# A change to a kernel

A Trainium2 kernel in Tile. Each change is traced through the code before it is run; then its result is given, and at the end why.

## The inputs

From the reference program:

~~~python
D_MODEL = 1024
BATCH = 1
SEQ = 512
DEPTH = 2
GRID_W = 64
CTX_LEN = 256
N_MIXERS = 2
NORM_EPS = 1e-6
FFN_HIDDEN = -(-8 * D_MODEL // (3 * 256)) * 256
LRU_WIDTH = D_MODEL
LRU_BLOCK = 256
LRU_BLOCKS = LRU_WIDTH // LRU_BLOCK
CONV_W = 4
CONV_LEFT = 1
RG_C = 8.0
MLA_HEADS = 8
Q_LORA = 384
KV_LORA = 256
QK_NOPE = 128
QK_ROPE = 64
V_HEAD = 128
SM_SCALE = (QK_NOPE + QK_ROPE) ** -0.5
Q_BLOCK = 128
ROPE_THETA = 10000.0
kernel_name = 'hybrid_rglru_mla_prefix_dit'
_drawn_inputs = setup_inputs
def setup_inputs(seed: int = 0) -> dict:
    key = jax.random.key(seed)
    ks = jax.random.split(key, 24)
    f32 = jnp.float32
    n_lru = (DEPTH + 1) // 2
    n_mla = DEPTH // 2
    r = LRU_WIDTH
    def nrm(k, shape, fan_in):
        return jax.random.normal(k, shape, f32) * fan_in ** -0.5
    def gain(k, shape):
        return 1.0 + 0.05 * jax.random.normal(k, shape, f32)
    a0 = jax.random.uniform(ks[14], (n_lru, 2, r), f32, 0.9, 0.999)
    s = a0 ** (1.0 / RG_C)
    lam = jnp.log(s) - jnp.log1p(-s)
    return {
        'x': jax.random.normal(ks[0], (BATCH, SEQ, D_MODEL), f32),
        'c': jax.random.normal(ks[1], (BATCH, D_MODEL), f32),
        'ctx': jax.random.normal(ks[2], (BATCH, CTX_LEN, D_MODEL), f32),
        'c_ctx': jax.random.normal(ks[3], (D_MODEL,), f32),
        'ada_w': nrm(ks[4], (DEPTH, D_MODEL, 6 * D_MODEL), D_MODEL),
        'ada_b': 0.01 * jax.random.normal(ks[5], (DEPTH, 6 * D_MODEL), f32),
        'norm_mix_g': gain(ks[6], (DEPTH, D_MODEL)),
        'norm_ffn_g': gain(ks[7], (DEPTH, D_MODEL)),
        'ffn_w_in': nrm(ks[8], (DEPTH, D_MODEL, 2 * FFN_HIDDEN), D_MODEL),
        'ffn_w_out': nrm(ks[9], (DEPTH, FFN_HIDDEN, D_MODEL), FFN_HIDDEN),
        'lru_w_in': nrm(ks[10], (n_lru, D_MODEL, 2 * r), D_MODEL),
        'lru_conv_w': nrm(ks[11], (n_lru, CONV_W, r), CONV_W),
        'lru_conv_b': 0.01 * jax.random.normal(ks[12], (n_lru, r), f32),
        'lru_gate_w': nrm(ks[13], (n_lru, 2, 2, LRU_BLOCKS, LRU_BLOCK, LRU_BLOCK), LRU_BLOCK),
        'lru_gate_b': 0.01 * jax.random.normal(ks[15], (n_lru, 2, 2, r), f32),
        'lru_lambda': lam,
        'lru_w_out': nrm(ks[16], (n_lru, r, D_MODEL), r),
        'mla_w_in': nrm(ks[17], (n_mla, D_MODEL, Q_LORA + KV_LORA + QK_ROPE), D_MODEL),
        'mla_q_norm_g': gain(ks[18], (n_mla, Q_LORA)),
        'mla_kv_norm_g': gain(ks[19], (n_mla, KV_LORA)),
        'mla_w_uq': nrm(ks[20], (n_mla, Q_LORA, MLA_HEADS * (QK_NOPE + QK_ROPE)), Q_LORA),
        'mla_w_ukv': nrm(ks[21], (n_mla, KV_LORA, MLA_HEADS * (QK_NOPE + V_HEAD)), KV_LORA),
        'mla_w_o': nrm(ks[22], (n_mla, MLA_HEADS * V_HEAD, D_MODEL), MLA_HEADS * V_HEAD),
        'final_norm_g': gain(ks[23], (D_MODEL,)),
    }
def setup_inputs(seed=0):
    import zlib
    import numpy as np
    out = dict(_drawn_inputs(seed))
    spreads = {}
    factors = {'norm_ffn_g': 2.865,
     'lru_conv_b': 2.921,
     'lru_gate_b': 8.0,
     'mla_q_norm_g': 8.0,
     'mla_kv_norm_g': 8.0}
    for name, (base, spread) in spreads.items():
        noise = np.random.default_rng([zlib.crc32(name.encode()), seed]).standard_normal(out[name].shape)
        drawn = base * np.exp(spread * noise) if base else spread * noise
        out[name] = jnp.asarray(drawn.astype(out[name].dtype))
    for name, factor in factors.items():
        out[name] = (out[name] * factor).astype(out[name].dtype)
    return out
~~~

## The kernel

This version passes the check below. Parts that the changes do not touch are left out, as marked.

~~~python
import math
from contextlib import ExitStack
import concourse.bass as bass
import concourse.tile as tile
from concourse import mybir
from concourse.masks import make_identity
from concourse._compat import with_exitstack
F32 = mybir.dt.float32
F32R = mybir.dt.float32r
AF = mybir.ActivationFunctionType
ALU = mybir.AluOpType
AX = mybir.AxisListType
P = 128
D = 1024
KT = D // P
SEQ = 512
CTX = 256
T = SEQ + CTX
NT = T // P
HID = 2816
EPS = 1e-6
HEADS = 8
NOPE = 128
ROPE = 64
SM_SCALE = (NOPE + ROPE) ** -0.5
LAT = slice(0, SEQ)
CTXS = slice(SEQ, T)
PARTS = (LAT, CTXS)
NB_W = 4
NB_RAW = 2
NB_ADA = 2
ENTRY_AT = (12, 6)
class Stream:
    def __init__(self, nc, raw_pool, w_pool):
        self.nc, self.raw_pool, self.w_pool = nc, raw_pool, w_pool
        self.loads, self.units = [], []
        self.loaded = self.split = self.base = 0
        self.raw, self.tiles, self.freed, self.pending = {}, {}, set(), []
        self.hold = 0
        self.low_engine = nc.gpsimd
    def load(self, cols, emit):
        self.loads.append([cols, emit, 0])
        return len(self.loads) - 1
    def unit(self, load, n, pieces):
        self.units.append((load, n, pieces))
        self.loads[load][2] += 1
        return len(self.units) - 1
    def fill(self):
        while self.loaded < min(len(self.loads), self.hold, min(self.raw, default=self.loaded) + NB_RAW):
            cols, emit, _ = self.loads[self.loaded]
            t = self.raw_pool.tile([P, 2048], F32, name=f"raw{self.loaded}", tag="raw")
            emit(t)
            self.raw[self.loaded] = t
            self.loaded += 1
    def advance(self, limit=1 << 30):
        nc = self.nc
        self.flush()
        while self.split < min(len(self.units), self.base + NB_W, limit):
# ... lines 59 to 61 left out
            hi = self.w_pool.tile([P, 1024], F32R, name=f"wh{i}", tag="wh")
            lo = self.w_pool.tile([P, 1024], F32R, name=f"wl{i}", tag="wl")
# ... lines 64 to 70 left out
    def _low(self, i):
        load, n, pieces = self.units[i]
        raw, (hi, lo) = self.raw[load], self.tiles[i]
        for dst, src in pieces:
            self.low_engine.tensor_tensor(dst(lo), src(raw), dst(hi).bitcast(F32), op=ALU.subtract)
        self.loads[load][2] -= 1
        if self.loads[load][2] == 0:
            del self.raw[load]
            self.fill()
    def flush(self):
        while self.pending:
            self._low(self.pending.pop(0))
    def get(self, i):
        if i in self.pending:
            self.flush()
        return self.tiles[i]
    def done(self, i):
        self.freed.add(i)
        while self.base in self.freed:
            self.freed.discard(self.base)
            del self.tiles[self.base]
            self.base += 1
        self.advance()
@with_exitstack
def kernel_body(ctx, tc, x, c, ctx_in, c_ctx, ada_w, ada_b, norm_mix_g, norm_ffn_g, ffn_w_in,
# ... lines 96 to 100 left out
    const = ctx.enter_context(tc.tile_pool(name="const", bufs=1))
    raw_pool = ctx.enter_context(tc.tile_pool(name="raw", bufs=NB_RAW))
    w_pool = ctx.enter_context(tc.tile_pool(name="w", bufs=NB_W))
    big = ctx.enter_context(tc.tile_pool(name="big", bufs=1))
    tmp = ctx.enter_context(tc.tile_pool(name="tmp", bufs=2))
    hstack, adastack = ExitStack(), ExitStack()
    hpool = hstack.enter_context(tc.tile_pool(name="h0", bufs=1, side="right"))
    hh = hpool.tile([P, KT, T], F32R, name="hh0")
    hl = hpool.tile([P, KT, T], F32R, name="hl0")
    ada_pool = adastack.enter_context(tc.tile_pool(name="ada", bufs=NB_ADA, side="right"))
    psm = ctx.enter_context(tc.tile_pool(name="psm", bufs=3, space=bass.MemoryType.PSUM))
    psa = ctx.enter_context(tc.tile_pool(name="psa", bufs=1, space=bass.MemoryType.PSUM))
    psx = ctx.enter_context(tc.tile_pool(name="psx", bufs=1, space=bass.MemoryType.PSUM))
    def ps_main(name):
        return psm.tile([P, 1024], F32, name=name, tag="main")
    def ps_aux(name):
        return psx.tile([P, 512], F32, name=name, tag="aux")
    ident = const.tile([P, P], F32, name="ident")
    make_identity(nc, ident)
    ones = const.tile([P, P], F32, name="ones")
# ... lines 121 to 123 left out
    xpool = xload.enter_context(tc.tile_pool(name="xload", bufs=1))
    rows_c = xpool.tile([16, P], F32, name="rows_c")
    rows_b = xpool.tile([P, P], F32, name="rows_b")
    rows_d = xpool.tile([101, P], F32, name="rows_d")
    nc.sync.dma_start(rows_c[0:8, :], c.rearrange("o (k p) -> (o k) p", p=P))
    nc.scalar.dma_start(rows_c[8:16, :], c_ctx.rearrange("(k p) -> k p", p=P))
    xtok = xpool.tile([P, NT, D], F32, name="xtok")
# ... lines 131 to 134 left out
    NQ, QK = 4, 2
    ada0_tiles = {}
    def ada0_load(q):
        for kq in range(KT // QK):
            t = xpool.tile([P, QK, 2, 256], F32, name=f"ada0_{q}_{kq}", tag="ada0", bufs=8)
            for ch in range(2):
                c0 = ch * D + q * 256
                nc.sync.dma_start(t[:, :, ch, :], ada_w[0, kq * QK * P:(kq + 1) * QK * P, c0:c0 + 256]
                                  .rearrange("(k p) n -> p k n", p=P))
            ada0_tiles[q, kq] = t
# ... lines 145 to 147 left out
    def ada_fill(eng=nc.gpsimd):
        while ada_state["loaded"] < len(adas) and ada_state["loaded"] < ada_state["used"] + NB_ADA:
            i = ada_state["loaded"]
            l, ch, k = adas[i]
            t = ada_pool.tile([P, 1024], F32, name=f"ada{i}", tag="ada")
            eng.dma_start(t, ada_w[l, k * P:(k + 1) * P, ch * D:(ch + 1) * D])
            ada_tiles[i] = t
            ada_state["loaded"] += 1
# ... lines 156 to 168 left out
    st = Stream(nc, raw_pool, w_pool)
    def flat(t):
        return t[:, :]
    def std_units(w, col0, ncols, row0=0, kt=KT, ucols=P):
        ln = st.load(kt * ncols, lambda t: nc.sync.dma_start(
            t[:, :kt * ncols].rearrange("p (k n) -> p k n", k=kt),
            w[row0:row0 + kt * P, col0:col0 + ncols].rearrange("(k p) n -> p k n", p=P)))
        ids = []
        for u in range(ncols // ucols):
            dst = lambda t: t[:, :kt * ucols].rearrange("p (k n) -> p k n", k=kt)
            src = lambda t, u=u: t[:, :kt * ncols].rearrange("p (k n) -> p k n", k=kt)[
                :, :, u * ucols:(u + 1) * ucols]
            ids.append(st.unit(ln, kt * ucols, [(dst, src)]))
        return ids
    u_units, gate_units = [None] * 4, [[None] * 2 for _ in range(4)]
    g_units, lo_units = [[None] * 2 for _ in range(4)], [[None] * 2 for _ in range(4)]
    def lru_out_unit(n, half):
        return std_units(lru_w_out[0], half * 512, 512, row0=n * 256, kt=2, ucols=512)[0]
    def lru_gate_unit(n, d):
        def emit(t):
            for g in range(2):
                nc.sync.dma_start(t[:, g * 512:(g + 1) * 512].rearrange("p (k n) -> p k n", k=2),
                                  lru_gate_w[0, d, g, n].rearrange("(k p) n -> p k n", p=P))
        return st.unit(st.load(1024, emit), 1024, [(flat, lambda t: t[:, :1024])])
    STEPS = (
# ... lines 194 to 204 left out
    for f in STEPS:
        if f[0] == "u" and f[2] == 0:
            u_units[f[1]] = std_units(lru_w_in[0], D + f[1] * 256, 256)
        elif f[0] == "g":
            g_units[f[1]][f[2]], = std_units(lru_w_in[0], f[1] * 256 + f[2] * P, P)
        elif f[0] == "o" and f[3] == 0:
            lo_units[f[1]][f[2]] = lru_out_unit(f[1], f[2])
        elif f[0] == 1 and gate_units[f[1]][f[2]] is None:
            gate_units[f[1]][f[2]] = lru_gate_unit(f[1], f[2])
    lo_units[3] = [lru_out_unit(3, i) for i in range(2)]
    HPH = (8, 8, 6)
    ffn_units = [[], []]
    def add_ffn(l):
        h0 = 0
        for nh in HPH:
# ... lines 220 to 225 left out
            for m in range(0, KT, 2):
                outs += std_units(ffn_w_out[l], m * P, 256, row0=h0 * P, kt=nh)
            ffn_units[l].append((ins, outs))
            h0 += nh
    add_ffn(0)
    mla = {}
    def add_mla():
        w = mla_w_in[0]
        v8 = lambda t, n: t[:, :8 * n].rearrange("p (k n) -> p k n", k=8)
        mla["ckv1"], = std_units(w, 512, 128)
        mla["ckv0"], = std_units(w, 384, 128)
        lc = st.load(8 * 64, lambda t: nc.sync.dma_start(
            v8(t, 64), w[:, 640:704].rearrange("(k p) n -> p k n", p=P)))
        mla["kr"] = st.unit(lc, 1024, [(lambda t: v8(t, 128)[:, :, 0:64], lambda t: v8(t, 64)),
                                       (lambda t: v8(t, 128)[:, :, 64:128], lambda t: v8(t, 64))])
        mla["cq"] = std_units(w, 0, 256) + std_units(w, 256, 128)
        mla["ukv"], mla["uqn"], mla["uqr"], mla["wo"] = [], [], [], []
        for p in range(4):
            lk = st.load(1024, lambda t, p=p: nc.sync.dma_start(
# ... lines 245 to 249 left out
            rq = lambda t: t[:, :1152].rearrange("p (k h n) -> p k h n", k=3, h=2)
            mla["ukv"].append(st.unit(lk, 1024, [(flat, lambda t: t[:, :1024])]))
            mla["uqr"].append(st.unit(lq, 384, [
                (lambda t: t[:, :384].rearrange("p (k h n) -> p k h n", k=3, h=2),
                 lambda t, rq=rq: rq(t)[:, :, :, 128:192])]))
            mla["uqn"].append(st.unit(lq, 768, [
                (lambda t: t[:, :768].rearrange("p (k h n) -> p k h n", k=3, h=2),
                 lambda t, rq=rq: rq(t)[:, :, :, 0:128])]))
            if p == 2:
                mla["wo"].append(wo_units(0))
        mla["wo"].append(wo_units(1))
    def wo_units(half):
        ids = []
        for q in range(2):
            ids += std_units(mla_w_o[0], q * 512, 512, row0=half * 512, kt=4, ucols=256)
        return ids
    add_mla()
    add_ffn(1)
    cols_b = const.tile([P, P], F32, name="cols_b")
    cols_d = const.tile([P, 101], F32, name="cols_d")
    csil = const.tile([P, KT, 32], F32, name="csil")
    dve.memset(csil, 0.0)
    srow = xpool.tile([16, P], F32, name="srow")
    ss6 = const.tile([P, NT], F32, name="ss6")
# ... lines 274 to 280 left out
    mod = const.tile([P, 2, 6, 2, KT], F32, name="mod")
    gm = const.tile([P, 4, 2, KT], F32, name="gm")
# ... lines 283 to 288 left out
    def ada0_step(q, kq):
        if kq == 0:
            ada_ps["q"] = psa.tile([P, 512], F32, name=f"psada0{q}", tag="ada")
        ps = ada_ps["q"]
        t = ada0_tiles.pop((q, kq)).rearrange("p k c n -> p k (c n)")
        for k2 in range(QK):
            k = kq * QK + k2
            for j in range(4):
                pe.matmul(ps[32 * j:32 * j + 32, :P], csil[:, k, :], t[:, k2, j * P:(j + 1) * P],
                          start=k == 0, stop=k == KT - 1)
    def ada0_evac(q):
        sb = tmp.tile([P, 256], F32, name=f"ada0sb{q}", tag="adasb", bufs=1)
        act.activation(sb[:, :P], ada_ps["q"][:, :P], AF.Copy)
        px = ps_aux(f"ada0x{q}")
        pe.transpose(px[:, :P], sb[:, :P], ident)
        pv = px[:, :P].rearrange("p (h j r) -> p h j r", h=2, j=2)
        for v in range(2):
            for ch in range(2):
                dve.tensor_tensor(mod[:, 0, ch, v, 2 * q:2 * q + 2], pv[:, ch, :, v],
                                  adab(0, ch)[:, 2 * q:2 * q + 2], op=ALU.add)
            dve.scalar_tensor_tensor(gm[:, 0, v, 2 * q:2 * q + 2], mod[:, 0, 1, v, 2 * q:2 * q + 2], 1.0,
                                     gcol(0)[:, 2 * q:2 * q + 2], op0=ALU.add, op1=ALU.mult)
    def ada_evac(wait=False):
        if ada_state["evac"] is None:
            return
        i, l, ch, sb = ada_state["evac"]
        if wait and ada_state["calls"] < 2:
            ada_state["calls"] += 1
            return
# ... lines 318 to 330 left out
    def ada_step(n=1):
        for _ in range(n):
# ... lines 333 to 338 left out
            if k == 0:
                ada_ps[0] = psa.tile([P, 512], F32, name=f"psada{i}", tag="ada")
# ... lines 341 to 347 left out
            if k == KT - 1:
                sb = tmp.tile([P, 256], F32, name=f"adasb{i}", tag="adasb", bufs=1)
                act.activation(sb, ps[:, :256], AF.Copy)
                ada_state["evac"], ada_state["calls"] = (i, l, ch, sb), 0
    def ada_until(l, ch):
        n = (l * 6 + ch - 1) * KT - ada_state["used"]
        if n > 0:
            ada_step(n)
        if n >= 0:
            ada_evac()
    xT = big.tile([P, KT, T], F32, name="xT")
    junk = hh.rearrange("p k t -> p (k t)")
    st.hold = 1
    st.fill()
    ada0_load(0)
    st.hold = 3
# ... lines 364 to 371 left out
    def to_cols(rows, n, cols):
        pt = ps_aux(f"pt_{n}")
        pe.transpose(pt[:, :n], rows, ident[:n, :n])
        dve.tensor_copy(cols, pt[:, :n])
    CTXG, LATG = (1, CTXS), (0, LAT)
    HALF0, HALF1 = (0, slice(0, 256)), (0, slice(256, SEQ))
    rst = const.tile([P, NT], F32, name="rst")
    acc = big.tile([P, T], F32, name="acc")
    def tiles_of(s):
        return range(s.start // P, s.stop // P)
    def rstd(ss, dst, n):
        dve.tensor_scalar(dst, ss, 1.0 / n, EPS, op0=ALU.mult, op1=ALU.add)
        act.activation(dst, dst, AF.Sqrt)
        dve.reciprocal(dst, dst)
    def col_rstd(sq, s, n, name):
        px = ps_aux(f"cst_{name}")
        r = tiles_of(s)
        for i, t in enumerate(r):
            pe.matmul(px[:, i:i + 1], sq[:, t * P:(t + 1) * P], ones[:, 0:1], start=True, stop=True)
        rstd(px[:, :len(r)], rst[:, r[0]:r[-1] + 1], n)
    def bcast(s, name, R, off):
        for i, t in enumerate(tiles_of(s)):
            dg = tmp.tile([P, P], F32, name=f"dg_{name}{t}", tag="dg")
            dve.tensor_scalar(dg, ident, rst[:, t:t + 1], None, op0=ALU.mult)
            pe.matmul(R[:, off + i * P:off + (i + 1) * P], ones, dg, start=True, stop=True)
    def norm_tile(k, w, l, ch, R, roff, group, hh, hl):
        v, s = group
        n = s.stop - s.start
        t = tmp.tile([P, T], F32, name=f"nt{w}_{k}_{s.start}", tag="nt")
        dve.scalar_tensor_tensor(t[:, :n], xT[:, k, s], gm[:, w, v, k:k + 1], R[:, roff:roff + n],
                                 op0=ALU.mult, op1=ALU.mult)
        act.activation(hh[:, k, s], t[:, :n], AF.Identity, bias=mod[:, l, ch, v, k:k + 1])
        return lambda: dve.scalar_tensor_tensor(
            hl[:, k, s], t[:, :n], mod[:, l, ch, v, k:k + 1], hh[:, k, s].bitcast(F32),
            op0=ALU.add, op1=ALU.subtract)
    class Norm:
        def __init__(self, w, l, ch, group, hh, hl, name):
            self.a = (w, l, ch)
            self.group, self.h, self.name, self.low = group, (hh, hl), name, None
        def stats(self):
            flush_acc()
            col_rstd(acc, self.group[1], D, self.name)
        def spread(self):
            self.R = ps_aux(f"R_{self.name}")
            bcast(self.group[1], self.name, self.R, 0)
        def tiles(self, k0, k1):
            for k in range(k0, k1):
                low, self.low = self.low, norm_tile(k, *self.a, self.R, 0, self.group, *self.h)
                if low:
                    low()
            if k1 == KT and self.low:
                self.low()
                self.low = None
# ... lines 425 to 443 left out
    def entry(units, na, nb):
        hh, hl = na.h
        def mm(j, k, g):
            u, ps, off, _ = units[j]
            wh, wl = st.get(u)
            mm3(ps, wk(wh, k), wk(wl, k), hh[:, k], hl[:, k], [g[1]], k == 0, k == KT - 1, off)
        first = [(j, k) for j in range(len(units)) if units[j][3] for k in range(KT)]
        for i, (j, k) in enumerate(first):
            mm(j, k, na.group)
            if i == len(first) - 1 - ENTRY_AT[0]:
                st.flush()
                nb.stats()
            if i == len(first) - 1 - ENTRY_AT[1]:
                nb.spread()
        low = None
        for k in range(KT):
            low, last = norm_tile(k, *nb.a, nb.R, 0, nb.group, hh, hl), low
            if last:
                last()
                if k - 1 < KT - 2:
                    for j in range(len(units)):
                        mm(j, k - 1, nb.group)
        low()
        for j in range(len(units)):
            for k in (KT - 2, KT - 1):
                mm(j, k, nb.group)
    accs = []
    sq_from = [None]
    def flush_acc():
        while accs:
            accs.pop(0)()
    def residual(m, ps, l, ch, group, stat):
        v, s = group
        dve.scalar_tensor_tensor(xT[:, m, s], ps[:, s], mod[:, l, ch, v, m:m + 1], xT[:, m, s],
                                 op0=ALU.mult, op1=ALU.add)
        flush_acc()
        if stat:
            if m == 0:
                act.activation(acc[:, s], xT[:, m, s], AF.Square)
            else:
                sq = sq_from[0](f"sq{l}{ch}{m}{s.start}")
                act.activation(sq[:, s], xT[:, m, s], AF.Square)
                accs.append(lambda: nc.gpsimd.tensor_tensor(acc[:, s], acc[:, s], sq[:, s], op=ALU.add))
    def mm3(ps, wh, wl, xh, xl, parts, first, last, off=0):
        for i, (a, b) in enumerate(((wh, xh), (wh, xl), (wl, xh))):
            for s in parts:
                pe.matmul(ps[:, off + s.start:off + s.stop], a, b[:, s],
                          start=first and i == 0, stop=last and i == 2)
    def wk(t, k, n=P):
        return t[:, k * n:(k + 1) * n]
    def prod(ps, unit, xh, xl, parts, kt=KT, off=0, at=None):
        wh, wl = st.get(unit)
        for k in range(kt):
            if at and k in at:
                at[k]()
            mm3(ps, wk(wh, k), wk(wl, k), xh[:, k], xl[:, k], parts, k == 0, k == kt - 1, off)
    SL = [LAT, CTXS]
    rstd(ss6, rst, D)
    R0 = ps_main("R0")
    for t in range(NT):
        dg = xpool.tile([P, P], F32, name=f"dgx{t}")
# ... lines 505 to 511 left out
    sp = const.tile([P, 16], F32, name="sp")
    lam = cols_d[:, 80:96]
    t1 = const.tile([P, 16], F32, name="t1")
    t2 = const.tile([P, 16], F32, name="t2")
    t3 = const.tile([P, 16], F32, name="t3")
    m4 = const.tile([P, 16], F32, name="m4")
    p4 = const.tile([P, 16], F32, name="p4")
    m8 = const.tile([P, 16], F32, name="m8")
    gbh = const.tile([P, 32], F32, name="gbh")
# ... lines 521 to 546 left out
    NKQ = KT // QK
    def first_mm(k, i):
        wh, wl = st.get(first3[i])
        mm3(p0[i], wk(wh, k), wk(wl, k), hh[:, k], hl[:, k], SL, k == 0, k == KT - 1)
# ... lines 551 to 590 left out
    lp = lru.enter_context(tc.tile_pool(name="lru", bufs=1))
    lt = lambda nm, tag, bufs, dt=F32, sh=T: lp.tile([P, sh] if isinstance(sh, int) else sh, dt,
                                                     name=nm, tag=tag, bufs=bufs)
    def conv(k, ps):
        y = lt(f"yc{k}", "yc", 2)
        act.activation(y, ps[:, :T], AF.Identity, scale=convw(1, k), bias=convb(k))
        for a, b in ((0, SEQ), (SEQ, T)):
            for tap, o in ((0, -1), (2, 1), (3, 2)):
                s0, s1 = max(a, a - o), min(b, b - o)
                dve.scalar_tensor_tensor(y[:, s0:s1], ps[:, s0 + o:s1 + o], convw(tap, k), y[:, s0:s1],
                                         op0=ALU.mult, op1=ALU.add)
        return y
    def conv_split(y, uh, ul, kk):
        act.activation(uh[:, kk, :], y, AF.Copy)
        dve.tensor_tensor(ul[:, kk, :], y, uh[:, kk, :].bitcast(F32), op=ALU.subtract)
    def lru_out(n, m, mt, group, stat=False):
        wh, wl = st.get(lo_units[n][m // 4])
        ps = ps_main(f"lo{n}_{m}")
        groups = (LATG, CTXG) if group is None else (group,)
        for k in range(2):
            o = k * 512 + (m % 4) * P
            mm3(ps, wh[:, o:o + P], wl[:, o:o + P], mt[0][:, k], mt[1][:, k],
                [g[1] for g in groups], k == 0, k == 1)
        for g in groups:
            residual(m, ps, 0, 2, g, stat)
# ... lines 616 to 632 left out
    def gates2(n, d, kk, y):
# ... lines 634 to 639 left out
        else:
            a = tmp.tile([P, T], F32, name=f"a{n}{d}{kk}", tag="nt")
# ... lines 642 to 647 left out
    def gates3(n, d, kk):
        a, (b, ti) = gs["a", d, kk], gs["t", d, kk]
        act.activation(b, b, AF.Sqrt, scale=0.25)
        dve.tensor_tensor(b, b, ti, op=ALU.mult)
        if d == 0:
            dve.tensor_tensor_scan(b[:, CTXS], a[:, CTXS], b[:, CTXS], 0.0, op0=ALU.mult, op1=ALU.add)
            dve.tensor_tensor_scan(b[:, LAT], a[:, LAT], b[:, LAT], b[:, T - 1:T],
                                   op0=ALU.mult, op1=ALU.add)
        else:
            dve.tensor_tensor_scan(b[:, ::-1], a[:, ::-1], b[:, ::-1], 0.0, op0=ALU.mult, op1=ALU.add)
            f = gs["t", 0, kk][0]
            dve.tensor_tensor(f, f, b, op=ALU.add)
    gel = {}
    def gelu_of(n, kk, ps):
        ge = lt(f"gel{n}_{kk}", "gel", 4)
        act.activation(ge, ps[:, :T], AF.Gelu_apprx_tanh)
        gel[n, kk] = ge
        st.done(g_units[n][kk])
        ada_step()
    def g_unit(n, kk):
        ps = ps_main(f"g{n}_{kk}")
        prod(ps, g_units[n][kk], hh, hl, SL)
        gelu_of(n, kk, ps)
    def out_part(n, half, part, mt):
        ada_until(0, 2)
        for m in range(half * 4 + part * 2, half * 4 + part * 2 + 2):
            lru_out(n, m, mt, None)
        if part == 1:
            st.done(lo_units[n][half])
            ada_step()
    def gated_states(n):
        tag = "m" if n < 3 else "u"
        mts[n] = [lt(f"m{i}{n}", f"{tag}{i}", 1, F32R, [P, 2, T]) for i in "hl"]
        for kk in range(2):
            y = gel[n, kk]
            dve.tensor_tensor(y, gs["t", 0, kk][0], y, op=ALU.mult)
            act.activation(mts[n][0][:, kk, :], y, AF.Copy)
        for kk in range(2):
            dve.tensor_tensor(mts[n][1][:, kk, :], gel[n, kk], mts[n][0][:, kk, :].bitcast(F32),
                              op=ALU.subtract)
    sq_from[0] = lambda name: lt(name, "tg0", 4)
    uc, ycs, mts = {}, {}, {}
    def new_block(n):
        uc[n] = [lt(f"u{i}{n}", f"u{i}", 1, F32R, [P, 2, T]) for i in "hl"]
    def u_unit(n, kk):
        ps = ps_main(f"u{n}_{kk}")
        prod(ps, u_units[n][kk], hh, hl, SL)
        ycs[n, kk] = conv(2 * n + kk, ps)
        if kk == 0:
            new_block(n)
        conv_split(ycs[n, kk], *uc[n], kk)
        st.done(u_units[n][kk])
        ada_step()
# ... lines 701 to 733 left out
    def last_lru(m):
        lru_out(3, m, mts[3], LATG, True)
        if m % 4 == 3:
            st.done(lo_units[3][m // 4])
    boundary([lambda m=m: last_lru(m) for m in range(KT)], na)
    lru.close()
    def ffn(l, na, nb, nxt):
# ... lines 741 to 743 left out
        hh, hl = na.h
        with ExitStack() as es:
            fp = es.enter_context(tc.tile_pool(name=f"ffn{l}", bufs=1))
            sq_from[0] = lambda name: fp.tile([P, T], F32, name=name, tag="sq", bufs=2)
            def pair_ps(nm):
                if l == 0:
                    return ps_main(nm + "g"), ps_main(nm + "u"), 0
                t = ps_main(nm)
                return t, t, SEQ
            for ph, (ins, outs) in enumerate(ffn_units[l]):
                nh = len(ins)
                ah = fp.tile([P, 8, T], F32R, name=f"ah{l}{ph}", tag="ah")
                al = fp.tile([P, 8, T], F32R, name=f"al{l}{ph}", tag="al")
                made = {}
                if ph == 0:
                    u = []
                    for j in range(2):
                        made[j] = [None, None, 0]
                        for i in range(2):
# ... lines 763 to 770 left out
                            made[j][i], made[j][2] = ps, off
                            u.append((ins[j][i], ps, off, True))
                    entry(u, na, nb)
                    st.low_engine = dve
                for j, (gu, uu) in enumerate(ins):
                    pg, pu, off = made.get(j, (None, None, 0))
                    if pg is None:
                        pg, pu, off = pair_ps(f"f{l}{ph}{j}")
                        prod(pg, gu, hh, hl, sl)
                        ada_step()
                        prod(pu, uu, hh, hl, sl, off=off)
                    elif pu is None:
                        pu, off = (ps_main(f"f{l}{j}1"), 0) if l == 0 else (pg, SEQ)
                        prod(pu, uu, hh, hl, sl, off=off)
                    sg = fp.tile([P, T], F32, name=f"sg{l}{ph}{j}", tag="sg", bufs=2)
                    act.activation(sg[:, :n], pg[:, :n], AF.Silu)
                    dve.tensor_tensor(sg[:, :n], sg[:, :n], pu[:, off:off + n], op=ALU.mult)
                    act.activation(ah[:, j, :n], sg[:, :n], AF.Copy)
                    dve.tensor_tensor(al[:, j, :n], sg[:, :n], ah[:, j, :n].bitcast(F32), op=ALU.subtract)
                    st.done(gu)
                    st.done(uu)
                    ada_step()
                if ph == 0:
                    ada_until(l, 5)
                lastp = ph == len(ffn_units[l]) - 1
                def out_tile(m, groups, done):
                    ps = ps_main(f"fo{l}{ph}{m}")
                    prod(ps, outs[m], ah, al, [g[1] for g in groups], kt=nh)
                    for g in groups:
                        residual(m, ps, l, 5, g, lastp)
                    if done:
                        st.done(outs[m])
                        ada_step()
                both = (gb, ga) if l == 0 else (LATG,)
                for m in range(4 if lastp else KT):
                    out_tile(m, both, True)
                if lastp:
                    if l == 0:
                        ada_until(1, 5)
                    for m in range(4, KT):
                        out_tile(m, (ga,), False)
                    boundary([lambda m=m: out_tile(m, (gb,), True) for m in range(4, KT)], nxt)
    na1 = Norm(1, 1, 0, CTXG, hh, hl, "m1a")
    nb1 = Norm(1, 1, 0, LATG, hh, hl, "m1b")
    ffn(0, na, nb, na1)
    adastack.close()
    def mla_mix():
        es = ExitStack()
        mp = es.enter_context(tc.tile_pool(name="mla", bufs=1))
        cosb = mp.tile([P, SEQ], F32, name="cosb")
        sinb = mp.tile([P, SEQ], F32, name="sinb")
        nc.scalar.dma_start(cosb, rope_cos)
        nc.scalar.dma_start(sinb, rope_sin)
        kvh = mp.tile([P, 2, T], F32R, name="kvh")
        kvl = mp.tile([P, 2, T], F32R, name="kvl")
        cqh = mp.tile([P, 3, SEQ], F32R, name="cqh")
        cql = mp.tile([P, 3, SEQ], F32R, name="cql")
        ka = mp.tile([P, T], F32R, name="ka")
        kb = mp.tile([P, T], F32R, name="kb")
        es1 = ExitStack()
        m1 = es1.enter_context(tc.tile_pool(name="mla1", bufs=1))
        ckv = m1.tile([P, 2, T], F32, name="ckv")
        akv = m1.tile([P, T], F32, name="akv")
        aq = acc[:, LAT]
        def squares(ps, n, accd, first):
            if first:
                act.activation(accd, ps[:, :n], AF.Square)
            else:
                sq = tmp.tile([P, T], F32, name=f"sqm{n}", tag="nt")
                act.activation(sq[:, :n], ps[:, :n], AF.Square)
                dve.tensor_tensor(accd, accd, sq[:, :n], op=ALU.add)
        def evac_sq(dst, ps, n, accd, first):
            act.activation(dst, ps[:, :n], AF.Copy)
            squares(ps, n, accd, first)
        def norm_lat(src, dh, dl, kt, n, g0, name, Rp):
            for k in range(kt):
                t = tmp.tile([P, T], F32, name=f"nl{name}{k}", tag="nt")
                dve.scalar_tensor_tensor(t[:, :n], src(k), cols_d[:, g0 + k:g0 + k + 1], Rp[:, :n],
                                         op0=ALU.mult, op1=ALU.mult)
                act.activation(dh[:, k, :], t[:, :n], AF.Copy)
                dve.tensor_tensor(dl[:, k, :], t[:, :n], dh[:, k, :].bitcast(F32), op=ALU.subtract)
        pA, pB, pC = ps_main("ckv1"), ps_main("ckv0"), ps_main("kr")
        entry([(mla["ckv1"], pA, 0, True), (mla["ckv0"], pB, 0, True), (mla["kr"], pC, 0, True)], na1, nb1)
        evac_sq(ckv[:, 1, :], pA, T, akv, True)
        evac_sq(ckv[:, 0, :], pB, T, akv, False)
        for u in ("ckv1", "ckv0", "kr"):
            st.done(mla[u])
        swap = [(i + 16) % 32 for i in range(32)]
        def rope(dst, src, sh, scale):
            dve.stream_shuffle(sh, src, swap)
            dve.scalar_tensor_tensor(dst, src, scale, cosb, op0=ALU.mult, op1=ALU.mult)
            dve.scalar_tensor_tensor(sh, sh, scale, sinb, op0=ALU.mult, op1=ALU.mult)
            dve.tensor_tensor(dst, dst, sh, op=ALU.add)
        cq = [psa.tile([P, 512], F32, name="cq0", tag="ada")]
        def cq_unit(k, at):
            if k == 1:
                t = ps_main("cq1")
                cq.extend([t[:, :SEQ], t[:, SEQ:]])
            prod(cq[k], mla["cq"][k], hh, hl, [LAT], at=at)
            squares(cq[k], SEQ, aq, k == 0)
            st.done(mla["cq"][k])
        def kv_norm():
            Rkv = ps_main("Rkv")
            bcast(slice(0, T), "kv", Rkv, 0)
            norm_lat(lambda k: ckv[:, k, :], kvh, kvl, 2, T, 99, "kv", Rkv)
        def cq_norm():
            Rq = ps_aux("Rq")
            bcast(LAT, "cq", Rq, 0)
            act.activation(aq, Rq, AF.Copy)
            norm_lat(lambda k: cq[k], cqh, cql, 3, SEQ, 96, "cq", aq)
        kro = m1.tile([P, T], F32, name="kro")
        ksh = m1.tile([P, SEQ], F32, name="ksh")
        st.low_engine = nc.gpsimd
        cq_unit(0, {6: lambda: col_rstd(akv, slice(0, T), 256, "kv")})
        act.activation(kro[:, CTXS], pC[:, CTXS], AF.Copy)
        rope(kro[:, LAT], pC[:, LAT], ksh, 1.0)
        act.activation(ka, kro, AF.Copy)
        dve.tensor_tensor(kb, kro, ka.bitcast(F32), op=ALU.subtract)
        cq_unit(1, {4: kv_norm})
        cq_unit(2, {})
        hstack.close()
        es1.close()
        op = es.enter_context(tc.tile_pool(name="headout", bufs=1))
        es2 = ExitStack()
        hp = es2.enter_context(tc.tile_pool(name="heads", bufs=1))
        vt = {}
        kt_ = {}
        qt = {}
        ot = {}
        def v_part(p, g):
            wh, wl = st.get(mla["ukv"][p])
            wv = lambda w, k: w.rearrange("p (k h s n) -> p k h s n", k=2, h=2, s=2)[:, k, :, 1, :]
            tiles = range(4) if g == 0 else range(4, 6)
            ps = ps_main(f"v{p}{g}")
            for i, t in enumerate(tiles):
                ts = slice(t * P, (t + 1) * P)
                o = ps[:, i * 256:(i + 1) * 256]
                for k in range(2):
                    pe.matmul(o, kvh[:, k, ts], wv(wh, k), start=k == 0, stop=False)
                    pe.matmul(o, kvl[:, k, ts], wv(wh, k), start=False, stop=False)
                    pe.matmul(o, kvh[:, k, ts], wv(wl, k), start=False, stop=k == 1)
            def evac():
                vt[p, g] = [hp.tile([P, len(tiles), 256], F32R, name=f"v{s}{p}{g}", tag=f"v{s}{g}",
                                    bufs=2 - g) for s in "hl"]
                split_ps(*vt[p, g], ps[:, :len(tiles) * 256].rearrange("p (t n) -> p t n", n=256))
            return evac
        def split_ps(dh, dl, ps):
            act.activation(dh, ps, AF.Copy)
            dve.tensor_tensor(dl, ps, dh.bitcast(F32), op=ALU.subtract)
        def k_part(h):
            p, i = divmod(h, 2)
            wh, wl = st.get(mla["ukv"][p])
            ps = ps_main(f"k{h}")
            for k in range(2):
                o = k * 512 + i * 256
                mm3(ps, wh[:, o:o + P], wl[:, o:o + P], kvh[:, k], kvl[:, k], SL, k == 0, k == 1)
            def evac():
                kt_[h] = (hp.tile([P, T], F32R, name=f"kh{h}", tag="kh", bufs=2),
                          hp.tile([P, T], F32R, name=f"kl{h}", tag="kl", bufs=2))
                split_ps(*kt_[h], ps[:, :T])
                if i == 1:
                    st.done(mla["ukv"][p])
            return evac
        def q_part(h):
            p, i = divmod(h, 2)
            wh, wl = st.get(mla["uqn"][p])
            ps = ps_main(f"q{h}")
            for k in range(3):
                o = k * 256 + i * P
                mm3(ps, wh[:, o:o + P], wl[:, o:o + P], cqh[:, k], cql[:, k], [LAT], k == 0, k == 2)
            q = [hp.tile([P, SEQ], F32R, name=f"q{c}{h}", tag=f"q{c}", bufs=2) for c in "hl"]
            qt[h] = q
            act.activation(q[0], ps[:, :SEQ], AF.Copy, scale=SM_SCALE)
            dve.scalar_tensor_tensor(q[1], ps[:, :SEQ], SM_SCALE, q[0].bitcast(F32),
                                     op0=ALU.mult, op1=ALU.subtract)
            if i == 1:
                st.done(mla["uqn"][p])
        qr = {}
        def qr_part(p):
            wh, wl = st.get(mla["uqr"][p])
            ps = ps_main(f"qr{p}")
            for k in range(3):
                mm3(ps, wk(wh, k), wk(wl, k), cqh[:, k], cql[:, k], [LAT], k == 0, k == 2)
            st.done(mla["uqr"][p])
            xs = tmp.tile([P, T], F32, name=f"qx{p}", tag="nt")[:, :SEQ]
            sh = tmp.tile([P, T], F32, name=f"qs{p}", tag="nt")[:, :SEQ]
            rope(xs, ps[:, :SEQ], sh, SM_SCALE)
            def parts():
                for i in range(2):
                    h = 2 * p + i
                    r, o = slice(64 * i, 64 * i + 64), slice(64 - 64 * i, 128 - 64 * i)
                    q = hp.tile([P, SEQ], F32R, name=f"qa{h}", tag="qa", bufs=3)
                    act.activation(q[r, :], xs[r, :], AF.Copy)
                    dve.tensor_tensor(q[o, :], xs[r, :], q[r, :].bitcast(F32), op=ALU.subtract)
                    qr[h] = (q, r)
            return parts
        KC = ((0, 384, 0), (384, 768, 512))
        small = const.tile([P, 3, 8], F32, name="small")
        def scores(h, qb, i):
# ... lines 970 to 973 left out
            for j, (a, b) in enumerate(prs):
                for k0, k1, o in KC:
                    pe.matmul(ps[:, o:o + 384], a, b[:, k0:k1], start=j == 0, stop=j == 4)
            sv = ps.rearrange("p (b n) -> p b n", b=2)[:, :, 0:384]
            sm = small[:, 0, i % 8:i % 8 + 1]
            sr = small[:, 1, i % 8:i % 8 + 1]
            pr = hp.tile([P, 2, 384], F32, name=f"p{h}{qb}", tag="pr", bufs=2)
            dve.tensor_reduce(sm, sv, axis=AX.XY, op=ALU.max, negate=True)
            act.activation(pr, sv, AF.Exp, bias=sm, accum_out=sr)
            dve.reciprocal(sr, sr)
            return pr, lambda: act.activation(pr, pr, AF.Copy, scale=sr)
        pth = {}
        def trans(h, qb, pr):
            if qb % 2 == 0:
                pth[0] = (hp.tile([P, NT, 256], F32R, name=f"pth{h}{qb}", tag="pth", bufs=1),
                          hp.tile([P, NT, 256], F32R, name=f"ptl{h}{qb}", tag="ptl", bufs=1))
            ph_, pl_ = pth[0]
            ps = ps_main(f"t{h}{qb}")
            for kb_ in range(NT):
                pe.transpose(ps[:, kb_ * P:(kb_ + 1) * P],
                             pr[:, kb_ // 3, (kb_ % 3) * P:(kb_ % 3 + 1) * P], ident)
            o = (qb % 2) * P
            pv = ps[:, :T].rearrange("p (t n) -> p t n", n=P)
            act.activation(ph_[:, :, o:o + P], pv, AF.Copy)
            return lambda: dve.tensor_tensor(pl_[:, :, o:o + P], pv, ph_[:, :, o:o + P].bitcast(F32),
                                             op=ALU.subtract)
        def pv_part(h, half, px):
            p, i = divmod(h, 2)
            ph_, pl_ = px
            ps = ps_aux(f"o{h}{half}")
            hs_ = slice(i * P, (i + 1) * P)
            for t in range(NT):
                vh, vl = vt[p, t // 4]
                for j, (a, b) in enumerate(((vh, ph_), (vh, pl_), (vl, ph_))):
                    pe.matmul(ps[:, :256], a[:, t % 4, hs_], b[:, t, :], start=t == 0 and j == 0,
                              stop=t == NT - 1 and j == 2)
            if half == 0:
                ot[h] = (op.tile([P, SEQ], F32R, name=f"oh{h}", tag="oh", bufs=5),
                         op.tile([P, SEQ], F32R, name=f"ol{h}", tag="ol", bufs=5))
            qs = slice(half * 256, half * 256 + 256)
            split_ps(ot[h][0][:, qs], ot[h][1][:, qs], ps[:, :256])
        def wo_tile(half, m, groups, done):
            u = mla["wo"][half][m // 2]
            wh, wl = st.get(u)
            ps = ps_main(f"wo{half}{m}")
            for k in range(4):
                o = k * 256 + (m % 2) * P
                oh, ol = ot[half * 4 + k]
                mm3(ps, wh[:, o:o + P], wl[:, o:o + P], oh, ol, [g[1] for g in groups], k == 0, k == 3)
            for g in groups:
                residual(m, ps, 1, 2, g, half == 1)
            if done and m % 2:
                st.done(u)
        k_part(0)()
        col_rstd(aq, LAT, 384, "cq")
        v_part(0, 0)()
        cq_norm()
        v_part(0, 1)()
        qr_part(0)()
        q_part(0)
        k_part(1)()
        q_part(1)
        seq = [(h, qb) for h in range(HEADS) for qb in range(4)]
        work = {}
        for h in range(2, HEADS):
            p = h // 2
            if h % 2:
                work[h - 1] = [lambda h=h: q_part(h), lambda: None, lambda h=h: k_part(h)()]
            else:
                parts = []
                work[h - 1] = [lambda h=h: k_part(h)(), lambda p=p, parts=parts: parts.append(qr_part(p)),
                               lambda h=h, parts=parts: (parts[0](), q_part(h)), lambda p=p: v_part(p, 0)()]
        late_v = {(2 * p, 1): p for p in range(1, 4)}
        prq, ptq = [], []
        for i, (h, qb) in enumerate(seq):
# ... lines 1049 to 1051 left out
            if prq:
                h_, q_, pr_ = prq.pop(0)
                trans(h_, q_, pr_)()
                if q_ % 2:
                    ptq.append((h_, q_ // 2, pth[0]))
            normalize()
            prq.append((h, qb, pr))
            ws = work.get(h, [])
            if qb < len(ws):
                ws[qb]()
            if (h, qb) in late_v:
                v_part(late_v[h, qb], 1)()
            if 18 <= i < 22:
                for m in range(2 * (i - 18), 2 * (i - 18) + 2):
                    wo_tile(0, m, (LATG,), True)
        trans(*prq.pop(0))()
        pv_part(HEADS - 1, 1, pth[0])
        es2.close()
        sqp = es.enter_context(tc.tile_pool(name="sq", bufs=2))
        sq_from[0] = lambda name: sqp.tile([P, T], F32, name=name, tag="sq")
        na2 = Norm(3, 1, 3, HALF0, None, None, "f1a")
        nb2 = Norm(3, 1, 3, HALF1, None, None, "f1b")
        for m in range(KT):
            wo_tile(1, m, (HALF0,), False)
        hpool = ctx.enter_context(tc.tile_pool(name="h1", bufs=1, side="right"))
        na2.h = nb2.h = (hpool.tile([P, KT, SEQ], F32R, name="hh1"), hpool.tile([P, KT, SEQ], F32R, name="hl1"))
        boundary([lambda m=m: wo_tile(1, m, (HALF1,), True) for m in range(KT)], na2)
        es.close()
        return na2, nb2
    na2, nb2 = mla_mix()
    class Final:
        def __init__(self, group, name):
            self.s, self.name = group[1], name
        def stats(self):
            flush_acc()
            col_rstd(acc, self.s, D, self.name)
            for k in range(KT):
                dve.tensor_scalar(xT[:, k, self.s], xT[:, k, self.s], fin_g[:, k:k + 1], None, op0=ALU.mult)
        def spread(self):
            for t in tiles_of(self.s):
                ps = ps_main(f"fin{t}")
                for k in range(KT):
                    pe.transpose(ps[:, k * P:(k + 1) * P], xT[:, k, t * P:(t + 1) * P], ident)
                o = raw_pool.tile([P, 2048], F32, name=f"fo{t}", tag="raw")[:, :D]
                act.activation(o, ps, AF.Copy, scale=rst[:, t:t + 1])
                nc.sync.dma_start(out[0, t * P:(t + 1) * P, :], o)
        def tiles(self, k0, k1):
            pass
    fa, fb = Final(HALF0, "fina"), Final(HALF1, "finb")
# ... lines 1101 to 1103 left out
_INS = ["x", "c", "ctx", "c_ctx", "ada_w", "ada_b", "norm_mix_g", "norm_ffn_g", "ffn_w_in", "ffn_w_out",
        "lru_w_in", "lru_conv_w", "lru_conv_b", "lru_gate_w", "lru_gate_b", "lru_lambda", "lru_w_out",
        "mla_w_in", "mla_q_norm_g", "mla_kv_norm_g", "mla_w_uq", "mla_w_ukv", "mla_w_o", "final_norm_g"]
_OUTS = [((1, 512, 1024), "float32")]
def _rope_tables():
    import numpy as np
    f = np.float32
    inv = (f(1.0) / (f(10000.0) ** (np.arange(0, 32, 2, dtype=f) / f(32)))).astype(f)
    tok = np.arange(SEQ)
    ang = [np.outer(inv, pos.astype(f)).astype(f) for pos in (tok // 64, tok % 64)]
    cos = np.concatenate([np.cos(a) for a in (ang[0], ang[0], ang[1], ang[1])]).astype(f)
    sin = np.concatenate([-np.sin(ang[0]), np.sin(ang[0]), -np.sin(ang[1]), np.sin(ang[1])]).astype(f)
    return (np.ascontiguousarray(np.concatenate([cos, cos])),
            np.ascontiguousarray(np.concatenate([sin, sin])))
def kernel(**inputs):
# ... lines 1119 to 1127 left out
    for name, a in given.items():
        arrays[f"in_{name}_dram"] = a
        args.append(nc.dram_tensor(f"in_{name}_dram", a.shape, _mybir.dt.from_np(a.dtype), kind="ExternalInput").ap())
    for i, (shape, dtype) in enumerate(_OUTS):
        dt = _mybir.dt.from_np(_np.dtype(dtype))
        args.append(nc.dram_tensor(f"out_{i}_dram", shape, dt, kind="ExternalOutput").ap())
# ... lines 1134 to 1138 left out
~~~

## The check

Each version is built for the chip and then run in the instruction-level simulator with its race detector on. The run must end, and the outputs must be finite and agree with the reference within bounds. A version can fail by a data race, a semaphore race, a deadlock, NaN or inf, wrong values, a read of memory that it has not written, or a refusal by the build. The simulator fills memory that was never written with NaN and refuses most reads of bytes that still belong to an earlier tile. Tile gives a tile its slot at its first write; tiles of one tag take their slots in the order in which the code first writes them, while other ready work may be reordered; a deadlock over slots is found when the kernel is built.

## Change 1, to the kernel above

~~~diff
--- before.py
+++ after.py
@@ -255,9 +255,8 @@
             mla["uqn"].append(st.unit(lq, 768, [
                 (lambda t: t[:, :768].rearrange("p (k h n) -> p k h n", k=3, h=2),
                  lambda t, rq=rq: rq(t)[:, :, :, 0:128])]))
-            if p == 2:
-                mla["wo"].append(wo_units(0))
-        mla["wo"].append(wo_units(1))
+        for half in range(2):
+            mla["wo"].append(wo_units(half))
     def wo_units(half):
         ids = []
         for q in range(2):
@@ -817,8 +816,8 @@
     def mla_mix():
         es = ExitStack()
         mp = es.enter_context(tc.tile_pool(name="mla", bufs=1))
-        cosb = mp.tile([P, SEQ], F32, name="cosb")
-        sinb = mp.tile([P, SEQ], F32, name="sinb")
+        cosb = mp.tile([P, SEQ], F32, name="cosb", tag="ropeh")
+        sinb = mp.tile([P, SEQ], F32, name="sinb", tag="ropel")
         nc.scalar.dma_start(cosb, rope_cos)
         nc.scalar.dma_start(sinb, rope_sin)
         kvh = mp.tile([P, 2, T], F32R, name="kvh")
@@ -853,8 +852,8 @@
         entry([(mla["ckv1"], pA, 0, True), (mla["ckv0"], pB, 0, True), (mla["kr"], pC, 0, True)], na1, nb1)
         evac_sq(ckv[:, 1, :], pA, T, akv, True)
         evac_sq(ckv[:, 0, :], pB, T, akv, False)
-        for u in ("ckv1", "ckv0", "kr"):
-            st.done(mla[u])
+        st.done(mla["ckv1"])
+        st.done(mla["ckv0"])
         swap = [(i + 16) % 32 for i in range(32)]
         def rope(dst, src, sh, scale):
             dve.stream_shuffle(sh, src, swap)
@@ -867,8 +866,9 @@
                 t = ps_main("cq1")
                 cq.extend([t[:, :SEQ], t[:, SEQ:]])
             prod(cq[k], mla["cq"][k], hh, hl, [LAT], at=at)
-            squares(cq[k], SEQ, aq, k == 0)
             st.done(mla["cq"][k])
+            for i in ((0,), (), (1, 2))[k]:
+                squares(cq[i], SEQ, aq, i == 0)
         def kv_norm():
             Rkv = ps_main("Rkv")
             bcast(slice(0, T), "kv", Rkv, 0)
@@ -877,16 +877,17 @@
             Rq = ps_aux("Rq")
             bcast(LAT, "cq", Rq, 0)
             act.activation(aq, Rq, AF.Copy)
-            norm_lat(lambda k: cq[k], cqh, cql, 3, SEQ, 96, "cq", aq)
+            return lambda: norm_lat(lambda k: cq[k], cqh, cql, 3, SEQ, 96, "cq", aq)
         kro = m1.tile([P, T], F32, name="kro")
         ksh = m1.tile([P, SEQ], F32, name="ksh")
         st.low_engine = nc.gpsimd
         cq_unit(0, {6: lambda: col_rstd(akv, slice(0, T), 256, "kv")})
+        cq_unit(1, {4: kv_norm})
         act.activation(kro[:, CTXS], pC[:, CTXS], AF.Copy)
         rope(kro[:, LAT], pC[:, LAT], ksh, 1.0)
         act.activation(ka, kro, AF.Copy)
         dve.tensor_tensor(kb, kro, ka.bitcast(F32), op=ALU.subtract)
-        cq_unit(1, {4: kv_norm})
+        st.done(mla["kr"])
         cq_unit(2, {})
         hstack.close()
         es1.close()
@@ -910,7 +911,7 @@
                     pe.matmul(o, kvl[:, k, ts], wv(wh, k), start=False, stop=False)
                     pe.matmul(o, kvh[:, k, ts], wv(wl, k), start=False, stop=k == 1)
             def evac():
-                vt[p, g] = [hp.tile([P, len(tiles), 256], F32R, name=f"v{s}{p}{g}", tag=f"v{s}{g}",
+                vt[p, g] = [op.tile([P, len(tiles), 256], F32R, name=f"v{s}{p}{g}", tag=f"v{s}{g}",
                                     bufs=2 - g) for s in "hl"]
                 split_ps(*vt[p, g], ps[:, :len(tiles) * 256].rearrange("p (t n) -> p t n", n=256))
             return evac
@@ -1007,9 +1008,14 @@
                 for j, (a, b) in enumerate(((vh, ph_), (vh, pl_), (vl, ph_))):
                     pe.matmul(ps[:, :256], a[:, t % 4, hs_], b[:, t, :], start=t == 0 and j == 0,
                               stop=t == NT - 1 and j == 2)
-            if half == 0:
-                ot[h] = (op.tile([P, SEQ], F32R, name=f"oh{h}", tag="oh", bufs=5),
-                         op.tile([P, SEQ], F32R, name=f"ol{h}", tag="ol", bufs=5))
+            if half == 0 and h < 5:
+                ot[h] = [op.tile([P, SEQ], F32R, name=f"o{c}{h}", tag=f"o{c}", bufs=5) for c in "hl"]
+            elif half == 0 and h == 5:
+                ot[h] = [mp.tile([P, SEQ], F32R, name=f"o{c}{h}", tag=f"rope{c}") for c in "hl"]
+            elif half == 0 and h == 6:
+                t = [op.tile([P, 4, 256], F32R, name=f"o{c}{h}", tag=f"v{c}0", bufs=2) for c in "hl"]
+                t = [x.rearrange("p t n -> p (t n)") for x in t]
+                ot[6], ot[7] = [x[:, :SEQ] for x in t], [x[:, SEQ:] for x in t]
             qs = slice(half * 256, half * 256 + 256)
             split_ps(ot[h][0][:, qs], ot[h][1][:, qs], ps[:, :256])
         def wo_tile(half, m, groups, done):
@@ -1024,17 +1030,19 @@
                 residual(m, ps, 1, 2, g, half == 1)
             if done and m % 2:
                 st.done(u)
-        k_part(0)()
+        k0 = k_part(0)
         col_rstd(aq, LAT, 384, "cq")
-        v_part(0, 0)()
-        cq_norm()
+        k0()
+        v0 = v_part(0, 0)
+        norm = cq_norm()
+        v0()
+        norm()
         v_part(0, 1)()
+        k_part(1)()
         qr_part(0)()
         q_part(0)
-        k_part(1)()
-        q_part(1)
         seq = [(h, qb) for h in range(HEADS) for qb in range(4)]
-        work = {}
+        work = {0: [lambda: q_part(1)]}
         for h in range(2, HEADS):
             p = h // 2
             if h % 2:
@@ -1061,10 +1069,12 @@
                 ws[qb]()
             if (h, qb) in late_v:
                 v_part(late_v[h, qb], 1)()
-            if 18 <= i < 22:
-                for m in range(2 * (i - 18), 2 * (i - 18) + 2):
-                    wo_tile(0, m, (LATG,), True)
+            if i >= 28:
+                wo_tile(0, i - 28, (LATG,), True)
+        wo_tile(0, 4, (LATG,), True)
         trans(*prq.pop(0))()
+        for m in (5, 6, 7):
+            wo_tile(0, m, (LATG,), True)
         pv_part(HEADS - 1, 1, pth[0])
         es2.close()
         sqp = es.enter_context(tc.tile_pool(name="sq", bufs=2))
~~~

### Trace

1. The hunks, in order.
- a: the `wo_units(0)` units move from after `p == 2` to the end of `add_mla`; touches stream order, tags `raw`, `wh`, `wl` (`NB_W` = 4).
- b: `cosb`/`sinb` get tags `ropeh`/`ropel` in `mp` (bufs 1).
- c: `st.done(mla["kr"])` leaves the loop after `entry`.
- d: `cq_unit` calls `st.done` first; squares of `cq[1]` move into `cq_unit(2)`; touches `aq`, tag `nt`.
- e: `cq_norm` returns `norm_lat` as a lambda.
- f: `cq_unit(1, {4: kv_norm})` moves ahead of the reads of `pC`; `st.done(kr)` follows them; touches PSUM tag `main` (bufs 3).
- g: `vt` tiles move from `hp` to `op`.
- h: `ot[5]` takes the rope tags, `ot[6]`, `ot[7]` share a tile of tags `vh0`/`vl0`.
- i: the prologue is reordered, `q_part(1)` goes into `work[0]`.
- j: `wo_tile(0, m)` moves to trips 28 to 31 and after the loop.

2. Hunks c and f, stream window. Let a be the index of `ckv1`; then `ckv0` a+1, `kr` a+2, `cq` a+3 to a+5, `ukv0` a+6. `advance` splits while `self.split < self.base + NB_W`. After the two `done` calls base is a+2, so units up to a+5 can be split. `cq_unit(0)` gets a+3 and `cq_unit(1)` gets a+4, both inside. Their `done` calls leave base at a+2 while `kr` is held. `st.done(mla["kr"])` moves base to a+5, and `cq_unit(2)` gets a+5. The loop body of `advance` is partly left out; by its printed bound no `get` misses.

3. Hunk f, tag `main`. `psm` has `bufs=3`, and each tile is `[P, 1024]` fp32, two banks. The order of first writes in the code is:
- `pA`, `pB`, `pC` in `entry`: all three slots.
- `cq[0]` is in `psa`, `col_rstd` uses `ps_aux`: no `main` slot.
- `t = ps_main("cq1")`, first written by `prod` at k = 0 of `cq_unit(1)`.
- `Rkv = ps_main("Rkv")`, written by `bcast` at k = 4.

`pA` and `pB` are read only by `evac_sq`, which comes earlier in the code, so two slots come free. `cq1` takes one and `Rkv` the other. In the old order `pC` was already read by then; now it is still live, giving `pC`, `cq1`, `Rkv`: three of three. It fits with nothing to spare.

4. Can anything need a fourth slot before one frees? `kv_norm` runs `norm_lat` on `Rkv`, using `nt` tiles, `ckv`, `cols_d`, all written earlier. `Rkv` then frees. The reads of `pC` (`act.activation(kro[:, CTXS], pC[:, CTXS], ...)` and `rope`) depend on `pC`, `cosb`, `sinb`, `ksh` and `kro`. `cq_unit(2)` writes `t[:, SEQ:]`, the second bank of `cq1`. The next `ps_main` is `k0`, after both releases.

5. Hunk d. k = 0 squares `cq[0]` with `first` true, writing `aq`. k = 1 squares nothing. k = 2 squares `cq[1]` and `cq[2]`, adding. All three are summed before `col_rstd(aq, LAT, 384, "cq")`; the sum is unchanged. `aq` is `acc[:, LAT]`, last read by `nb1.stats()` in `entry`, which precedes.

6. Hunks e and i, prologue slots. `cq1` stays live until `norm()`. `k0` takes a second slot, `v00` the third. `k0()` evacuates before `v_part(0, 0)`. `Rq` is in `aux`, after `cst_cq` is read by `rstd`. `v0()` evacuates, `norm()` reads `cq[k]` and `aq` and writes `cqh`/`cql`, freeing `cq1`. `qr_part(0)` and `q_part(0)` read `cqh` afterwards. `rst` columns 0 to 3 are rewritten by `col_rstd(aq, ...)` after `bcast(..., "kv")` has read them.

7. Stream through the prologue. After `cq2`, base is `ukv0`, window `ukv0`, `uqr0`, `uqn0`, `ukv1`. `k_part(1)()` frees `ukv0` after both `v_part(0, ·)`. `qr_part(0)` frees `uqr0`; `q_part(1)` at trip 0 frees `uqn0`, well before head 1 at trip 4. Base is then `ukv1`, which `k_part(2)` needs at trip 4.

8. Hunks a and j, stream tail. Order is now `ukv3`, `uqr3`, `uqn3`, `wo0[0..3]`, `wo1[0..3]`. `qr_part(3)` at trip 21 frees `uqr3`; `q_part(7)` at trip 24 frees `uqn3`; `late_v[(6, 1)]` at trip 25 reads `ukv3`; `k_part(7)()` at trip 26 frees it. Base becomes `wo0[0]` and all four units enter the window. Trips 28 to 31 run m = 0 to 3, freeing units 0 and 1 at odd m; m = 4 to 7 follow, using units 2 and 3. Every m from 0 to 7 runs once, and each reads `ot[0..3]`, complete long before. All precede `wo_tile(1, ...)`, which alone takes the statistics.

9. Timing of `pv_part`. Its call in the loop is in lines left out. `ptq.append` for (h, half 0) happens at trip 4h+2, so the call comes no earlier. `pth` has bufs 1 and is retaken at trip 4h+3, so the call is due by then. Half 1 is appended at 4h+4 and due by 4h+5.

10. Hunk h, heads 0 to 4: five tiles per tag, `bufs=5`; no slot is reused, so the late `wo_tile(0)` blocks nothing.

11. Head 5. Tags `ropeh`, `ropel` match hunk b; sizes are 512 × 4 bytes on both sides. The last reader of `cosb`/`sinb` is `rope` in `qr_part(3)`, `work[5][1]`, trip 21. `ot[5]` is first written at trip 22 or 23. The release precedes the write in code order. Both column halves are written by `split_ps` before `wo_tile(1)` reads.

12. Heads 6 and 7. Tag `vh0` has two slots: `v00`, `v10` (trip 7), `v20` (trip 15), `v30` (trip 23), then `ot[6]` at trip 26 or 27. Is `v20` free? Its last reader is `pv_part(5, 1)`, trip 24 or 25. It is. `v30` itself needs `v10` free, last read by `pv_part(3, 1)` near trip 17. The tile is 4 × 256 = 1024 columns: `ot[6]` is 0:512, `ot[7]` is 512:1024. For h = 7 no branch fires and `ot[7]` already exists. The four `split_ps` calls cover all 1024 columns. The tile lives in `op`, which survives `es2.close()`; hunk g is what gives that.

13. Space. The `v` tags are 2 × 2 × 4096 + 2 × 2048 = 20480 bytes per partition, moved from `hp` to `op`; during the heads the sum is the same. After `es2.close()` they remain, while `hp` returns `kh`/`kl` 12288, `qh`/`ql` 8192, `qa` 6144, `pr` 6144, `pth`/`ptl` 12288: 45056 bytes. New then are `sqp` 6144 and `h1` 32768: 38912. That is below the head-phase level, so the peak is not raised.

14. Tail slots. `wo_tile(0, 4)` holds one `main` tile, released by its `residual`; the last `trans` takes another. `pth[0]` is untouched by `wo_tile`. No new instruction kind or operand type appears.

15. Weighing. No fault follows from the printed lines. The tightest spots are the full `main` tag in step 3, closed by `evac_sq` freeing `pA` and `pB`, and `ot[6]` taking a `vh0` slot, closed by `v20`'s last read in `pv_part(5, 1)` preceding it. The forecast is a pass.

Verdict before the run: it passes the check (chance of passing: 82 in 100).

### Result

The version passed the check.

## Why change 1 passed

A near version deadlocked:

~~~text
DeadlockException: Deadlock detected!
Tile raw82_9998 (needed by I-9999, InstDMACopy from kernel.py::173) is waiting for a slot of tag 'raw' of pool 'raw' (bufs=2); all of that tag's slots are held by raw80_9658, raw81_9820.
Tile nt3_0_0_9949 (needed by I-9950, InstTensorScalarPtr from kernel.py::400) is waiting for a slot of tag 'nt' of pool 'tmp' (bufs=2); all of that tag's slots are held by oh5_9154, ol5_9155.
Tile wo17_10038 (needed by I-10039, InstMatmult from kernel.py::489) is waiting for a slot of tag 'main' of pool 'psm' (bufs=3); all of that tag's slots are held by wo14_9956, wo15_9981, wo16_10012.
[cut]
~~~

From that version to this one:

~~~diff
--- before.py
+++ after.py
@@ -817,6 +817,6 @@
         es = ExitStack()
         mp = es.enter_context(tc.tile_pool(name="mla", bufs=1))
-        cosb = mp.tile([P, SEQ], F32, name="cosb")
-        sinb = mp.tile([P, SEQ], F32, name="sinb")
+        cosb = mp.tile([P, SEQ], F32, name="cosb", tag="ropeh")
+        sinb = mp.tile([P, SEQ], F32, name="sinb", tag="ropel")
         nc.scalar.dma_start(cosb, rope_cos)
         nc.scalar.dma_start(sinb, rope_sin)
@@ -1012,5 +1012,5 @@
                 ot[h] = [op.tile([P, SEQ], F32R, name=f"o{c}{h}", tag=f"o{c}", bufs=5) for c in "hl"]
             elif half == 0 and h == 5:
-                ot[h] = [tmp.tile([P, T], F32R, name=f"o{c}{h}", tag="nt")[:, :SEQ] for c in "hl"]
+                ot[h] = [mp.tile([P, SEQ], F32R, name=f"o{c}{h}", tag=f"rope{c}") for c in "hl"]
             elif half == 0 and h == 6:
                 t = [op.tile([P, 4, 256], F32R, name=f"o{c}{h}", tag=f"v{c}0", bufs=2) for c in "hl"]
~~~

The riskiest place is the storage of `ot[5]`. It is first written by `pv_part(5, 0)` and read by every `wo_tile(1, m, ...)`, including the `HALF1` calls inside `boundary(..., na2)`. The deciding rule is the slot rule: a tile takes a slot of its tag at its first write, and it keeps the slot until its last use.

The near version put both tiles in tag `nt` of `tmp`, which has `bufs=2`. The message shows `nt3_0_0_9949`, the tile `norm_tile` makes for `na2` (w = 3, k = 0, start 0), waiting while `oh5_9154` and `ol5_9155` hold both slots. Those free only after the k = 1 matmuls of the last `wo_tile(1, 7, ...)` call, the `HALF1` one. The message shows `wo17_10038` waiting for a `main` slot held by `wo14_9956`, `wo15_9981` and `wo16_10012`. Those three likely wait for their `residual` on DVE, queued behind the blocked I-9950; the cut message does not print that link. Tile finds such a cycle while building, so no program results.

The passing line `mp.tile([P, SEQ], F32R, name=f"o{c}{h}", tag=f"rope{c}")` reuses the slots of `cosb` and `sinb` instead. Their last reader is `rope` in `qr_part(3)` at trip 21, before the first write of `ot[5]`, and no later tile asks for those tags. Not run on a chip.

The trace in hindsight. The forecast was right. Step 11 decided it: `cosb` and `sinb` are last read at trip 21, before `ot[5]` is written. It did not state the other half, that no later tile requests `ropeh` or `ropel` while `ot[5]` lives through `boundary`; the near version broke there. Step 15 ranked `main` and `vh0` as tightest and omitted this spot. One clause of step 4 is false: the `nt` tiles of `norm_lat` are not written earlier, since `norm_lat` creates and writes them itself. The step's conclusion holds. Step 9, and the trips of `pv_part` used in steps 11 and 12, rested on the left-out loop lines; steps 2, 7 and 8 rested partly on the left-out body of `advance`. The pass settles those doubts and the space estimate of step 13 for the build.

To carry over. When a long-lived tile is moved into another tag's slots, check both ends: the earlier holder's last read precedes the first write, and no later tile of that tag needs the new tile's slot before the new tile's last reader can run.
